# A change to a kernel

A Trainium2 kernel in raw Bass. Each change is traced through the code before it is run; then its result is given, and at the end why.

## The inputs

From the reference program:

~~~python
D_MODEL = 1024
BATCH = 1
SEQ = 512
DEPTH = 1
DEC_BATCH = 8
DEC_SEQ = 4
PAST_LEN = 4096
PAGE_SIZE = 128
MIX_WIDTH = D_MODEL
GROUP_W = MIX_WIDTH // 4
D_FF = 2816
NORM_EPS = 1e-6
A_CONV = 3
A_COLS = 3 * GROUP_W
B_CONV = 31
B_LN_EPS = 1e-5
B_COLS = 2 * GROUP_W
C_HEAD = 64
C_HEADS = GROUP_W // C_HEAD
C_DECAY_LORA = 32
C_A_LORA = 32
C_V_LORA = 16
C_G_LORA = 64
C_GN_EPS = 64e-5
C_COLS = 3 * GROUP_W + C_DECAY_LORA + C_A_LORA + C_G_LORA
POOL_WINDOWS = (2, 4, 8, 16)
POOL_GROUPS = len(POOL_WINDOWS)
POOL_GW = GROUP_W // POOL_GROUPS
POOL_BUF = max(POOL_WINDOWS) - 1
D_COLS = GROUP_W
IN_COLS = A_COLS + B_COLS + C_COLS + D_COLS
kernel_name = 'hymba_style_conv_rwkv7_pool_macaron_decoder_step'
~~~

The reference program's inputs, by name, type and shape:

~~~text
x_prompt: float32 [1, 512, 1024]
x_sample: float32 [8, 4, 1024]
state_conv_a: float32 [1, 8, 2, 256]
state_conv_b: float32 [1, 8, 30, 256]
state_shift_c: float32 [1, 8, 896]
state_wkv_c: float32 [1, 8, 4, 64, 64]
state_pool_d: float32 [1, 8, 15, 256]
ffn1_pre_g: float32 [1, 1024]
ffn1_post_g: float32 [1, 1024]
ffn1_w_gate: float32 [1, 1024, 2816]
ffn1_w_up: float32 [1, 1024, 2816]
ffn1_w_down: float32 [1, 2816, 1024]
mix_pre_g: float32 [1, 1024]
mix_post_g: float32 [1, 1024]
w_in: float32 [1, 1024, 2432]
w_out: float32 [1, 1024, 1024]
a_conv_w: float32 [1, 3, 256]
b_conv_w: float32 [1, 31, 256]
b_conv_b: float32 [1, 256]
b_ln_g: float32 [1, 256]
b_ln_b: float32 [1, 256]
c_mu: float32 [1, 896]
c_w0: float32 [1, 256]
c_w2: float32 [1, 32, 256]
c_a0: float32 [1, 256]
c_a2: float32 [1, 32, 256]
c_g2: float32 [1, 64, 256]
c_v0: float32 [0, 256]
c_v1: float32 [0, 256, 16]
c_v2: float32 [0, 16, 256]
c_k_k: float32 [1, 256]
c_k_a: float32 [1, 256]
c_r_k: float32 [1, 4, 64]
c_ln_g: float32 [1, 256]
c_ln_b: float32 [1, 256]
d_w: float32 [1, 4, 64, 64]
d_scale: float32 [1, 256]
ffn2_pre_g: float32 [1, 1024]
ffn2_post_g: float32 [1, 1024]
ffn2_w_gate: float32 [1, 1024, 2816]
ffn2_w_up: float32 [1, 1024, 2816]
ffn2_w_down: float32 [1, 2816, 1024]
~~~

## The kernel

This version passes the check below. Parts that the changes do not touch are left out, as marked.

~~~python
import numpy as np
from contextlib import ExitStack
import concourse.bass as bass
from concourse import mybir
F32 = mybir.dt.float32
F32R = mybir.dt.float32r
ALU = mybir.AluOpType
ACT = mybir.ActivationFunctionType
MUL, ADD, SUB = ALU.mult, ALU.add, ALU.subtract
P = 128
D = 1024
KD = D // P
NP_, NB, NT = 512, 8, 4
NS = NB * NT
N = NP_ + NS
H = N // 2
HP = NP_ - H
# ... lines 18 to 28 left out
IN_TILES = (16, 12, 13, 10, 11, 14, 15, 17, 18, 6, 7, 8, 9, 4, 5, 0, 1, 2, 3)
NIN = len(IN_TILES)
# ... lines 31 to 41 left out
for _name, _k in (("ident", P), ("ones", P), ("hb", P), ("mask", C + P), ("lev", 6 * C), ("scan", N), ("cnt", 32),
# ... lines 43 to 53 left out
def constants():
    c = np.zeros((P, NCON), np.float32)
    s, t = np.arange(P)[:, None], np.arange(P)[None, :]
    c[:, CCOL["ident"]:][:, :P] = s == t
# ... lines 58 to 81 left out
def program(nc, a, o):
    with ExitStack() as ctx:
        sems = {}
        def S(name):
            if name not in sems:
                sems[name] = ctx.enter_context(nc.semaphore(name))
            return sems[name]
# ... lines 89 to 124 left out
        seven = at("ffn", "seven", [2, 4, 4, H], F32R, offset=TB)
        raw2 = at("ffn", "raw2", [2, KD, P], offset=TB + 32 * 4 * H)
        qb = at("ffn", "qb", [2, N], offset=TB + 32 * 4 * H)
        qq = at("ffn", "qq", [4, H], offset=TB + 32 * 4 * H + 8 * N)
        sums = (at("ffn", "sums0", [4, N], offset=XH), at("ffn", "sums1", [4, N], offset=XH + KD * 4 * N))
        five = (at("ffn", "five0", [H], offset=WH + 7 * 16 * P), at("ffn", "five1", [H], offset=WH + 15 * 16 * P))
# ... lines 131 to 181 left out
        s0t = at("wkv", "s0t", [2, NB, C])
# ... lines 183 to 200 left out
        def pair(n):
            return ps[:, 2 * n:2 * n + 2, 0:H]
# ... lines 203 to 206 left out
        ident, ones, hb = C_("ident"), C_("ones"), C_("hb")
# ... lines 208 to 213 left out
        FFN2 = MIX0 + NIN + KD + 1
        assert FFN_UNITS % 4 == 0 and FFN2 % 4 == 0
        SKIP = MIX0 + NIN
# ... lines 217 to 233 left out
        def product(pe, out, s, order, right_h, right_l, before=None, opens=True, closes=True, parts=(0, 1)):
            for j in order:
                if before:
                    before(j)
                for left, right in ((wh, right_h), (wh, right_l), (wl, right_h)):
                    first, final = left is wh and right is right_h, left is wl
                    for n in parts:
                        last = pe.matmul(out[:, n], left[:, s, j], right[:, j, n * H:n * H + H], start=first and opens and j == order[0],
# ... lines 242 to 245 left out
        def window(t):
            n, j = divmod(t, 3)
            return slice(n * H + (0, P, H - P)[j], n * H + (0, P, H - P)[j] + P)
# ... lines 249 to 253 left out
        def spread_root_pe(pe):
            pe.wait_ge(S("n_rec"), 1)
            for t in range(6):
                k, j = divmod(t, 3)
                wide = P if j < 2 else H - 2 * P
                last = pe.matmul(ps[:, 6 + k, P * j:P * j + wide], st[:, 2, t:t + 1].to_broadcast([P, P]),
                                 ident[:, P - wide:P], start=True, stop=True)
# ... lines 261 to 272 left out
        def part_of(h):
            return slice(H * h, H * h + H)
# ... lines 275 to 285 left out
        def half_spread_pe(pe, n, h, second):
            pe.wait_ge(S("n_rec"), mark(n, h, second) + 1)
            src = st2[:, 3] if second else st[:, 2]
            for j in range(3):
                wide = P if j < 2 else H - 2 * P
                last = pe.matmul(ps[:, 4 + 2 * second + h, P * j:P * j + wide],
                                 src[:, 3 * h + j:3 * h + j + 1].to_broadcast([P, P]), ident[:, P - wide:P], start=True, stop=True)
# ... lines 293 to 301 left out
        def half_rb_act(act, n, h, second):
            act.wait_ge(S("n_spread"), mark(n, h, second) + 1)
            act.activation((rb if second else rbp)[:, part_of(h)], ps[:, 4 + 2 * second + h, 0:H], ACT.Copy,
# ... lines 305 to 544 left out
        def final_dve(dve, leave_half):
# ... lines 546 to 550 left out
            def final_update(h, k):
                dve.wait_ge(S("n_spread"), mark(5, h) + 1)
                dve.scalar_tensor_tensor(tb3[:, k % 3, part_of(h)], f[:, k, part_of(h)], par_("g5", k), ps[:, 4 + h, 0:H], MUL, MUL
# ... lines 554 to 593 left out
        def sum_(n):
            return sums[n // 2][:, :, H + P * (n % 2):H + P * (n % 2) + P]
        def both_sums(n):
            return sums[n][:, :, H:H + 2 * P].rearrange("p k (s n) -> p s k n", s=2)
# ... lines 598 to 605 left out
        def fast_bank(s, n):
            return ps[:, 4 * (s % 2) + n, 0:H]
# ... lines 608 to 650 left out
        def fast_pe(pe, q, g, i, s, dn):
# ... lines 652 to 655 left out
            k1, k2, c1, c2 = slice(0, 4), slice(4, KD), slice(0, H), slice(H, N)
# ... lines 657 to 672 left out
        def fast_copy(act, q, g, i, s, k):
# ... lines 674 to 680 left out
            to = (silu[:, s % 2, 0:H], five[s % 2][:], silu[:, s % 2, H:N], h32[:, s % 2, H:N])[k]
            act.activation(to, fast_bank(s, (0, 1, 0, 0)[k]), ACT.Copy).then_inc(S("f_copy"), 1)
        def fast_first(dve, q, g, i, s):
# ... lines 684 to 686 left out
            dve.tensor_tensor(silu[:, s % 2, 0:H], fast_bank(s, 2), silu[:, s % 2, 0:H], ADD)
        def fast_gate(dve, q, g, i, s):
            n = 16 * q + GROUPS[g][0] - FAST0 + s
            dve.wait_ge(S("f_copy"), i * 8 + (4 * n + 4))
            dve.tensor_tensor(h32[:, s % 2, H:N], h32[:, s % 2, H:N], five[s % 2][:], ADD).then_inc(S("f_part"), 1)
            dve.wait_ge(S("f_done"), i * 14 + (7 * (n + 1) + 6))
            dve.tensor_tensor(silu[:, s % 2, H:N], fast_bank(s, 1), silu[:, s % 2, H:N], ADD).then_inc(S("gate"), 1)
        def fast_hidden(dve, q, g, i, s):
# ... lines 695 to 698 left out
            dve.tensor_tensor(h32[:, s % 2, H:N], silu[:, s % 2, H:N], h32[:, s % 2, H:N], MUL)
            dve.wait_ge(S("f_done"), i * 14 + (7 * (n + 1) + 7))
            dve.wait_ge(S("h_lo"), i * 2 + (FT * q + f0 + s + 1))
            dve.tensor_tensor(h32[:, s % 2, 0:H], silu[:, s % 2, 0:H], fast_bank(s, 0), MUL).then_inc(S("h_mul"), 1)
# ... lines 703 to 802 left out
        def rows_hi_act(act, q, k, u):
            act.wait_ge(S("q_row"), 8 * q + 4 + k + 1)
            act.wait_ge(S("unit_done"), SPL + u)
            act.activation(xh[:, k, 0:H], qb[:, 0, 0:H], ACT.Copy)
            act.activation(xh[:, 4 + k], qb[:, 1], ACT.Copy).then_inc(S("q_act"), 1)
        def rows_lo_dve(dve, q, k):
            dve.wait_ge(S("q_act"), 8 * q + 4 + k + 1)
            dve.tensor_tensor(xl[:, k, 0:H], qb[:, 0, 0:H], xh[:, k, 0:H].bitcast(F32), SUB)
            dve.tensor_tensor(xl[:, 4 + k], qb[:, 1], xh[:, 4 + k].bitcast(F32), SUB).then_inc(S("q_lo"), 1)
        def ffn_pool(pool, q, u0):
            done = S("f_sum")
            for k in range(4):
# ... lines 815 to 817 left out
                b11, b12, b21, b22 = qb[:, 0, 0:H], qb[:, 0, H:N], qb[:, 1, 0:H], qb[:, 1, H:N]
# ... lines 819 to 827 left out
        def ffn_sp(sp, q, u0, begun=0):
            u = u0
            for g, (f0, nf) in enumerate(GROUPS):
                if g:
                    fast_sp(sp, q, g, u)
                    sp.wait_ge(S("f_lo"), 10 + 5 * (16 * q + f0 - FAST0 + nf - 1))
                    for s in range(2):
                        to = raw2[:, s, 0:nf, :].rearrange("p k n -> p (k n)")
                        sp.dma_start(to, a[f"w_d{q}_{g}"][s]).then_inc(S(f"w_full{s}"), 16)
                    sp.wait_ge(S("f_lo"), 10 + 5 * (16 * q + f0 - FAST0 + nf))
                    for s in range(2, KD):
                        load(sp, u, 0, s, a[f"w_d{q}_{g}"][s], nf)
# ... lines 840 to 845 left out
                with sp.Fori(0, 2) as i:
                    for s in range(4):
                        load(sp, u, i, s, a[f"w_d{q}_{g}"][bass.ds(i * 4 + s, 1)].rearrange("a p n -> p (a n)"), nf)
# ... lines 849 to 982 left out
        def ffn_dve(dve, q, u0, n):
# ... lines 984 to 1006 left out
                    split_lo(dve, u + 4, s // 4, s % 4, KD)
                    if s % 2:
                        hidden_dve(dve, q, u, s // 4, f0, 1 + s % 4 // 2)
                        sums_lo_dve(dve, q, s // 2)
                    else:
                        rows_mul_dve(dve, q, s // 2, False)
                u += 2 * nf
                for s in range(KD):
                    split_lo(dve, u, 0, s, nf)
                    if s == 1:
                        hidden_dve(dve, q, u - 2 * nf, 0, f0, nf - 1)
                    if s >= 2:
                        down_dve(dve, q, u, g, s - 2, n)
                    if 2 <= s < 6:
                        rows_lo_dve(dve, q, s - 2)
                    if 1 <= s < 5:
                        rows_mul_dve(dve, q, s - 1, True)
                u += KD
            squares_dve(dve, n, 3)
            def leave_half(h, d):
                if h:
                    unit_done(dve, u - KD, 0, d)
                else:
                    dve.wait_ge(S("half_done"), 4 * (n // 2) + d - 3)
                dve.wait_ge(S("d_out"), 20 * q + 4 + KD + d + 1)
                c = part_of(h)
                dve.tensor_tensor(f[:, d, c], ps[:, 2 * (d - 4) + h, 0:H], f[:, d, c], ADD).then_inc(S("f_half"), 1)
            if n == 5:
                final_dve(dve, leave_half)
            else:
                hand_over_dve(dve, n, u, leave_half)
        def in_pair(m):
            return m if m < 4 else m % 2
        OUT_D, OUT_A = 5, 4
        OUT0 = NIN + 1
        def in_out(eng, m):
            eng.wait_ge(S("in_dve"), m + 1)
        def steps(t, at_, pad):
            return t[..., at_:at_ + NB * (pad + NT)].rearrange("p (b c) -> p b c", c=pad + NT)[:, :, pad:]
        def comp(t):
            return t.rearrange("p (b c) -> p b c", c=NT)
        def pieces(dst, m, at_, pad):
            src = pair(in_pair(m))
            return ((dst[:, pad:pad + H], src[:, 0], rb[:, 0:H]), (dst[:, pad + H:pad + NP_], src[:, 1, 0:HP], rb[:, H:NP_]),
                    (steps(dst, at_, pad), comp(src[:, 1, HP:H]), comp(rb[:, NP_:N])))
        class Chain:
            def __init__(self, eng, name):
                self.eng, self.name, self.n = eng, name, 0
            def __call__(self, ins):
                self.n += 1
                ins.then_inc(S(self.name), 1)
                self.eng.wait_ge(S(self.name), self.n)
        def mixer_sp(sp):
            for m in range(NIN):
                load(sp, MIX0, 0, m, a["w_in"][m], KD)
# ... lines 1062 to 1067 stand in the diff
                    in_out(sp, DD1)
                    ds_ = db[:, :, 527:].rearrange("p i (b c) -> p i b c", c=19)
                    for i in range(2):
                        sp.dma_start(o["o_d"][:, i, 0:15], db[:, i, 512:527]).then_inc(S("out_d"), 16)
                        sp.dma_start(o["o_d"][:, i, 15:].rearrange("p (b c) -> p b c", c=15), ds_[:, i, :, 4:]).then_inc(S("out_d"), 16)
            for m in range(4):
                load(sp, MIX0, 0, OUT0 + m, a["w_out"][m], KD)
            sp.wait_ge(S("au"), 2)
            us = ub[:, :, 514:].rearrange("p i (b c) -> p i b c", c=6)
# ... lines 1077 to 1083 stand in the diff
                sp.dma_start(o["o_b"][:, i, 0:30], zb[:, i, 512:542]).then_inc(S("out"), 16)
                sp.dma_start(o["o_b"][:, i, 30:].rearrange("p (b c) -> p b c", c=30), zs[:, i, :, 4:]).then_inc(S("out"), 16)
            for m in range(4, KD):
                load(sp, MIX0, 0, OUT0 + m, a["w_out"][m], KD)
            sp.wait_ge(S("c_s"), NC_)
            sp.dma_start(o["o_sp"], sfin[:]).then_inc(S("out"), 16)
            sp.wait_ge(S("q10"), 2)
            sp.dma_start(o["o_ss"], s0t[:]).then_inc(S("out"), 16)
        def tap(eng, k, p):
            w = par[:, PCOL["bw"] + 2 * k + p:PCOL["bw"] + 2 * k + p + 1]
            z1 = zb[:, p, k:k + NP_]
            y1 = yb[:, p, 0:NP_]
            if k == 0:
                return eng.tensor_scalar(y1, z1, w, par_("bb", p), MUL, ADD)
            return eng.scalar_tensor_tensor(y1, z1, w, y1, MUL, ADD)
        wide = tmp2[:, 1, 0:NB // 2 * NT * CONVB].rearrange("p (b t k) -> p b t k", b=NB // 2, k=CONVB)
        def windows(eng, n):
            if n >= 8:
                return eng.tensor_scalar(yb[:, n - 8, DT], yb[:, n - 8, DT], par_("bb", n - 8), None, ADD)
            n, what = divmod(n, 2)
            p, h = divmod(n, 2)
            if what == 0:
                z = zb[:, p, 542:].rearrange("p (b c) -> p b c", c=34)[:, 4 * h:4 * h + 4, 0:NT]
                over = bass.AP(z.tensor, z.offset, [list(d) for d in z.ap] + [[1, CONVB]])
                w = par[:, PCOL["bw"] + p:PCOL["bw"] + 2 * CONVB:2].unsqueeze(1).unsqueeze(1)
                return eng.tensor_tensor(wide, over, w.to_broadcast([P, NB // 2, NT, CONVB]), MUL)
            return eng.tensor_reduce(comp(yb[:, p, DT])[:, 4 * h:4 * h + 4], wide, mybir.AxisListType.X, ADD)
        def mixer_pool(pool):
            pool.wait_ge(S("in_sta"), 16)
            pool.wait_ge(S("n_rb"), 5)
            pool.wait_ge(S("h_x_new"), 2 * KD)
            z = lambda name, k, c: stap[:, SCOL[name]:SCOL[name] + 2 * NB * c].rearrange("p (i b c) -> p i b c", i=2, c=c)[:, k]
            pool.memset(pc[:, :, 0:1], 0.0)
            pool.tensor_copy(pc[:, :, 513:].rearrange("p i (b c) -> p i b c", c=5)[:, :, :, 0],
                             stap[:, 0:7 * NB].rearrange("p (i b) -> p i b", b=NB)).then_inc(S("pads"), 1)
            pool.memset(ub[:, :, 0:2], 0.0)
            pool.memset(zb[:, :, 0:30], 0.0)
            for i in range(2):
                pool.tensor_copy(ub[:, i, 514:].rearrange("p (b c) -> p b c", c=6)[:, :, 0:2], z("u", i, 2))
                last = pool.tensor_copy(zb[:, i, 542:].rearrange("p (b c) -> p b c", c=34)[:, :, 0:30], z("z", i, 30))
            last.then_inc(S("pads"), 1)
            in_out(pool, V1)
            s3 = so[:, 0:7 * (1 + NB)].rearrange("p (i c) -> p i c", i=7)
            pool.tensor_copy(s3[:, :, 0:1], pc[:, :, 512:513])
            pool.tensor_copy(s3[:, :, 1:], pc[:, :, 513:].rearrange("p i (b c) -> p i b c", c=5)[:, :, :, 4]).then_inc(S("so"), 1)
            pool.wait_ge(S("xm"), 7)
            pool.wait_ge(S("so"), 1)
            pool.memset(db[:, :, 0:15], 0.0)
            for i in range(2):
                last = pool.tensor_copy(db[:, i, 527:].rearrange("p (b c) -> p b c", c=19)[:, :, 0:15], z("d", i, 15))
            last.then_inc(S("pads"), 1)
            in_out(pool, DD1)
            pool.wait_ge(S("lora"), 6)
            pool.wait_ge(S("pads"), 3)
            pool.tensor_tensor(d1[:, :, 1:], db[:, :, 1:], db[:, :, :-1], ADD).then_inc(S("pool_d"), 1)
            pool.wait_ge(S("pool_d"), 1)
            pool.tensor_tensor(d2[:, :, 3:], d1[:, :, 3:], d1[:, :, 1:-2], ADD).then_inc(S("pool_d"), 1)
            pool.wait_ge(S("pool_d"), 2)
            pool.tensor_tensor(d1[:, 1, 7:], d2[:, 1, 7:], d2[:, 1, 3:-4], ADD).then_inc(S("pool_d"), 1)
            pool.wait_ge(S("pool_d"), 3)
            pool.tensor_tensor(d2[64:P, 1, 15:], d1[64:P, 1, 15:], d1[64:P, 1, 7:-8], ADD).then_inc(S("pool_d"), 1)
            do = Chain(pool, "pool_steps")
            pool.wait_ge(S("pool_d"), 4)
            pool.wait_ge(S("fac"), 2)
            pool.wait_ge(S("out_d"), OUT_D * 16)
            pool.wait_ge(S("out_a"), OUT_A * 16)
            in_out(pool, NIN - 1)
            do(pool.memset(sst[:], 0.0))
            for t in range(4):
                wkv_pool(pool, t, do)
        NSTAGE = 13
        HOPS = {2: "in0", 3: "u0", 4: "s0", 5: "in1", 6: "u1", 7: "s1", 8: "y"}
        BESIDE = {(0, 2): "q0", (0, 3): "q1", (0, 4): "q2", (0, 5): "q3", (0, 6): "q4", (0, 7): "q5", (0, 12): "q6",
                  (1, 2): "q7", (1, 4): "q8", (1, 6): "q9", (1, 7): "w2", (2, 2): "w3", (2, 3): "x0", (2, 5): "x1",
                  (2, 4): "y0", (2, 6): "y1", (3, 3): "y2", (3, 5): "y3", (3, 11): "b_mean", (3, 12): "b_var"}
        STAGES = [(0, 0), (0, 1)]
        for t in range(4):
            for s in range(2, NSTAGE):
                STAGES.append((t, s))
                if t < 3 and s in (8, 9):
# ... lines 1164 to 1170 stand in the diff
            step = BESIDE.get((t, s), "none")
            if step[0] in "qx":
                TURNS[0].append((step[0], int(step[1:])))
            if step in ("b_mean", "b_var"):
                TURNS[0].append(("b", 0 if step == "b_mean" else 1))
        TURNS[0].append(("b", 2))
        def side(name):
            return 1 if name in TURNS[1] else 0
        def bank(name, p):
            return ps[:, 2 * (1 - side(name)) + p]
        def left(pe, name, p):
            if name[0] == "r":
                pe.wait_ge(S(f"r{name[2]}"), 2 * name[1] + p + 1)
            elif name[0] == "q":
                pe.wait_ge(S(f"q{name[1]}"), p + 1)
            elif name[0] == "x":
                pe.wait_ge(S("q10"), name[1] + 1)
            else:
                pe.wait_ge(S(("b_cen", "b_dev", "b_norm")[name[1]]), (2, 1, 2)[name[1]])
        def freed(pe, name, p):
            turns = TURNS[side(name)]
            n = turns.index(name) - 1
            while n >= 0 and turns[n][0] == "x" and turns[n][1] != p:
                n -= 1
            if n >= 0:
                left(pe, turns[n], p)
        def freed_all(pe, k):
            for name in TURNS[1 - k][-2:]:
                for p in range(2):
                    left(pe, name, p)
        def wait_job(eng, t, s, p):
            eng.wait_ge(S("job"), 2 * STAGES.index((t, s)) + p + 1)
        hp = [slice(0, 64), slice(64, P)]
        HC = "p (h c) -> p h c"
        def span(t, c):
            return slice(P * t + C * c, P * t + C * c + C)
        def keys(of, rows, p, t, c):
            return of[p][rows, 2 * P * t + P * c:2 * P * t + P * c + P]
        def rows(c):
            return hp[1 - c]
        def cols(c):
            return slice(C * (1 - c), C * (1 - c) + C)
        def wkv_pe(pe, t, s):
            tok_ = slice(P * t, P * t + P)
            def job(p):
                freed(pe, ("r", t, s), p)
                return bank(("r", t, s), p)
            for p in range(2):
                if s == 0:
                    b = job(p)
                    for c in range(2):
                        pe.transpose(b[:, P * c:P * c + P], keys(hk, slice(0, P), p, t, c), ident)
                    last = pe.transpose(b[:, 2 * P:3 * P], v[:, p, tok_], ident)
                elif s == 1:
# ... lines 1225 to 1230 stand in the diff
                            last = pe.matmul(b[hp[c], C * h:C * h + C], tt_[hp[c], t % 2, p, 1, h], ident[hp[c], C * c:C * c + C],
                                             start=True, stop=True)
                elif s % 2:
                    pe.wait_ge(S(f"r{s - 1}"), 2 * t + p + 1)
                    b = job(p)
                    for h in range(2):
                        for c in range(2):
                            last = pe.matmul(b[hp[c], C * h:C * h + C], nib[hp[c], t % 2, p, h], tt_[hp[c], t % 2, p, 0, h], start=True, stop=True)
                else:
                    pe.wait_ge(S(f"r{s - 1}"), 2 * t + p + 1)
                    b = job(p)
                    for h in range(2):
                        if s < 12:
                            for c in range(2):
                                pe.matmul(b[hp[c], C * h:C * h + C], tt_[hp[c], t % 2, p, 1, h], xx[hp[c], p, h], start=True, stop=True)
                        for c in range(2):
                            last = pe.matmul(b[hp[c], P + C * h:P + C * h + C], xx[hp[c], p, h], tt_[hp[c], t % 2, p, 1, h],
                                             start=True, stop=True)
                last.then_inc(S("job"), 1)
            if s == 1:
                b = [job(h) for h in range(2)]
                for p in range(2):
                    for c in range(2):
                        at_ = (2 * p + 1 - c) * P
                        for h in range(2):
                            last = pe.matmul(b[h][:, at_:at_ + P].rearrange("p (a n) -> p a n", a=2), keys(sk, hp[h], p, t, c),
                                             ar[hp[h], p, :, span(t, c)], start=True, stop=True)
                last.then_inc(S("job"), 2)
            if (t, s) == (0, 1):
                in_out(pe, NIN - 1)
                pe.wait_ge(S("d_out_y"), 2)
            if s == 4:
                if t >= 2:
                    pe.wait_ge(S("c_u"), 2 * (t - 2) + 2)
                for p in range(2):
                    pe.wait_ge(S("ak"), 2 * t + 2)
                    pe.wait_ge(S("r0"), 2 * t + p + 1)
                    for h in range(2):
                        k = P * p + C * h
                        for c in range(2):
                            last = pe.matmul(ps[rows(c), 4 + t % 2, k:k + C], akb[hp[c], p, h], bv[hp[c], t % 2, p, 2, C * h:C * h + C],
                                             start=k == 0, stop=t == 0, skip_group_check=True)
                if t == 0:
                    last.then_inc(S("c_injob"), 1)
        def chain_pe(pe, t, hop):
            if hop == "none":
                return
            k = t % 2
            if hop in ("in0", "in1"):
                c = int(hop[2])
                ch = 2 * t + c
                if ch:
                    pe.wait_ge(S("c_s"), ch)
                    for p in range(2):
# ... lines 1285 to 1296 left out
                for p in range(2):
                    pe.wait_ge(S("r12"), 2 * t + p + 1)
                    for h in range(2):
                        q = P * p + C * h
                        last = pe.matmul(ps[rows(c), 4 + k, 256 + q:256 + q + C], tf[rows(c), p, h],
                                         rhs[rows(c), p, C * h:C * h + C], start=True, stop=True)
                last.then_inc(S("c_ujob"), 1)
            elif hop in ("s0", "s1"):
                c = int(hop[1])
                ch = 2 * t + c
                pe.wait_ge(S("uv"), t + 1)
                pe.wait_ge(S("c_u"), ch + 1)
                for p in range(2):
                    last = pe.matmul(ps[:, 6, P * p:P * p + P], bv[:, k, p, c], uv[:, k, p, c], start=ch == 0 and p == 0, stop=True,
                                     skip_group_check=True)
                last.then_inc(S("c_sjob"), 1)
            else:
                out_pe(pe, t, 1)
        def out_pe(pe, t, c):
            ch, k = 2 * t + c, t % 2
            if c == 0 and t:
                pe.wait_ge(S("y_out"), t)
            if c == 0:
                pe.wait_ge(S("r1"), 2 * t + 2)
            for p in range(2):
                own = slice(P * p + C * c, P * p + C * c + C)
                if ch:
                    pe.matmul(ps[:, 7, own], sst[:, (ch - 1) % 2, p], ar[:, p, 1, span(t, c)], start=p + c == 0, stop=False,
                              skip_group_check=True)
                for h in range(2):
                    last = pe.matmul(ps[hp[h], 7, own], uv[:, k, p, c, C * h:C * h + C], rbk[:, k, p, h, cols(c)],
                                     start=ch == 0 and p == 0, stop=True, skip_group_check=True)
            if c == 1:
                last.then_inc(S("c_yjob"), 1)
        def wkv_act(act, t, s):
            def done(p):
                wait_job(act, t, s, p)
                return bank(("r", t, s), p)
            for p in range(2):
                if s == 0:
                    act.activation(bv[:, t % 2, p].rearrange("p a b -> p (a b)"), done(p)[:, 0:3 * P], ACT.Copy).then_inc(S("r0"), 1)
                if s == 2:
                    act.activation(tt_[:, t % 2, p, 0], done(p)[:, 0:P].rearrange(HC, h=2), ACT.Copy).then_inc(S("r2"), 1)
                if s in (4, 6, 8, 10):
                    act.activation(tt_[:, t % 2, p].rearrange("p k h c -> p (k h c)"), done(p)[:, 0:2 * P], ACT.Copy).then_inc(S(f"r{s}"), 1)
                if s == 12:
                    act.activation(tf[:, p], done(p)[:, P:2 * P].rearrange(HC, h=2), ACT.Copy).then_inc(S("r12"), 1)
        yc = ar[:, :, 0, :]
        def chain_act(act, t, hop):
            k = t % 2
            two = "p (a b) -> p a b"
            if hop in ("in0", "in1"):
                c = int(hop[2])
                act.wait_ge(S("c_injob"), 2 * t + c + 1)
                act.activation(rhs[rows(c)], ps[rows(c), 4 + k, 0:256].rearrange(two, a=2), ACT.Copy).then_inc(S("c_in"), 1)
            if hop in ("u0", "u1"):
                c = int(hop[1])
                act.wait_ge(S("c_ujob"), 2 * t + c + 1)
                act.activation(uv[rows(c), k, :, c], ps[rows(c), 4 + k, 256:512].rearrange(two, a=2), ACT.Copy).then_inc(S("c_u"), 1)
            if hop in ("s0", "s1"):
                ch = 2 * t + int(hop[1])
                act.wait_ge(S("c_sjob"), ch + 1)
                act.wait_ge(S("pool_steps"), 1)
                for h in range(2):
                    dst = sst[hp[h], ch % 2, :, C * h:C * h + C] if ch < NC_ - 1 else sfin[hp[h]]
                    last = act.activation(dst, ps[hp[h], 6, 0:256].rearrange(two, a=2)[:, :, C * h:C * h + C], ACT.Copy)
                last.then_inc(S("c_s"), 1)
            if hop == "y":
                act.wait_ge(S("c_yjob"), t + 1)
                act.activation(yc[:, :, P * t:P * t + P], ps[:, 7, 0:256].rearrange(two, a=2), ACT.Copy).then_inc(S("y_out"), 1)
        def wkv_pool(pool, t, do):
            for s in range(NSTAGE):
                if s == 0:
                    pool.wait_ge(S("r0"), 2 * t + 2)
                    do(pool.tensor_copy(uv[0:64, t % 2, :, 0], bv[0:64, t % 2, :, 2]))
                    do(pool.tensor_copy(uv[64:P, t % 2, :, 1], bv[64:P, t % 2, :, 2]))
                    pool.sem_inc(S("uv"), 1)
                q_pool(pool, BESIDE.get((t, s), "none"), do)
            for c in range(2):
                if t or c:
                    if t:
                        pool.wait_ge(S("c_s"), 2 * t)
                    for p in range(2):
                        do(pool.tensor_scalar(dg[:, p, c], ident, pend[:, p, 2 * t + c:2 * t + c + 1], None, MUL))
                    pool.sem_inc(S("dg"), 1)
        def wkv_dve(dve, t, s, fill):
            def done(p):
                wait_job(dve, t, s, p)
                return bank(("r", t, s), p)
            def scores(u):
                return ps[:, 2:4].rearrange("p h (i c w k) -> p h i c w k", i=2, c=2, w=2)
            def own(u, c, kind):
                return scores(u)[hp[c if kind == "b" else 1 - c], :, :, c, 0]
            hik = "p i h k -> p h i k"
            strict = C_("mask", C).unsqueeze(1).unsqueeze(1)
            if s == 1:
                wait_job(dve, t, s, 1)
                for c in range(2):
                    dve.tensor_tensor(nib[hp[c], t % 2].rearrange(hik), own(t, c, "b"), strict[hp[c]].to_broadcast([64, 2, 2, C]), MUL
                                      ).then_inc(S("near"), 1)
                four = nib[:, t % 2].rearrange("p i h k -> p (i h) k")
                dve.wait_ge(S("near"), 3 * t + 2)
                dve.tensor_tensor(four, four, C_("idc", C).unsqueeze(1).to_broadcast([P, 4, C]), ADD).then_inc(S("near"), 1)
                dve.wait_ge(S("near"), 3 * t + 3)
                dve.tensor_tensor(tt_[:, t % 2, :, 1], nib[:, t % 2], C_("lev", C).unsqueeze(1).unsqueeze(1).to_broadcast([P, 2, 2, C]), MUL
                                  ).then_inc(S("tt1"), 1)
            elif s % 2:
                l = s // 2
                for p in range(2):
                    dve.tensor_tensor(xx[:, p], done(p)[:, 0:P].rearrange(HC, h=2),
                                      C_("lev", C, l * C).unsqueeze(1).to_broadcast([P, 2, C]), MUL).then_inc(S(f"r{s}"), 1)
            if (t, s) == (0, 1) or s == 11 and t < 3:
                u = t if s == 1 else t + 1
                for c in range(2):
                    r = hp[1 - c]
# ... lines 1412 to 1416 left out
            if s % 2 and (s > 1 or t == 0):
                fill(FILL[(t, s)])
# ... lines 1419 to 1424 left out
        def q_pe(pe, step):
# ... lines 1426 to 1429 left out
            for p in range(2):
                if step == "q0":
                    b = job(0, p)
                    for k, src in enumerate((v[:, p, DT], sample(hk, p, 0))):
                        pe.transpose(b[0:NS, P * k:P * k + P], src, ident)
                    for k, src in enumerate((v[:, p, DT], sample(hk, p, 1))):
                        last = pe.matmul(b[NS:2 * NS, P * k:P * k + P], src, ident, start=True, stop=True)
# ... lines 1437 to 1444 left out
                if step == "q3":
                    b = job(3, p)
                    pe.wait_ge(S("in_s0"), 16)
                    for h in range(2):
                        for n in range(NB):
                            own = slice(NP_ + NT * n, NP_ + NT * n + NT)
                            last = pe.matmul(b[hp[h], 0:2 * NS].rearrange("p (k t) -> p k t", k=2)[:, :, NT * n:NT * n + NT],
                                             s0t[hp[h], p, n], ar[hp[h], p, :, own], start=True, stop=True)
                    last.then_inc(S("q_job"), 1)
                if step == "q4":
                    b = job(4, p)
                    pe.wait_ge(S("q_lev"), p + 1)
                    for h in range(2):
                        last = pe.matmul(b[0:NS, NS * h:NS * h + NS], qnlv[0:NS, 0, p, h], ident[0:NS, 0:NS], start=True, stop=True)
# ... lines 1459 to 1471 left out
                if step == "q7":
# ... lines 1473 to 1476 left out
                    pe.matmul(b[0:NS, 0:P], qs0[:, p, 0], ident, start=True, stop=False)
# ... lines 1478 to 1505 left out
            if step == "b_mean":
# ... lines 1507 to 1512 left out
                for p in range(2):
                    for n in range(2):
                        last = pe.matmul(bank(("b", 0), n)[:, 0:H], ones, yb[:, p, n * H:n * H + H], start=p == 0, stop=p == 1)
# ... lines 1516 to 1524 left out
            if step == "b_root":
# ... lines 1526 to 1528 left out
                for t in range(4):
                    pe.matmul(bank(("b", 2), 0)[:, tok(t)], st[:, 2, t:t + 1].to_broadcast([P, P]), ident, start=True, stop=True)
                pe.matmul(bank(("b", 2), 1)[:, 0:NS], st[:, 2, 4:5].to_broadcast([P, P]), ident[:, P - NS:P], start=True, stop=True
                          ).then_inc(S("b_spread"), 1)
        def q_act(act, step):
# ... lines 1534 to 1537 left out
            if step == "y0":
                unit_done(act, MIX0, 0, NIN - 1)
                in_out(act, NIN - 1)
# ... lines 1541 to 1583 left out
        def q_dve(dve, step):
# ... lines 1585 to 1588 left out
            for p in range(2):
# ... lines 1590 to 1603 left out
                if step == "q4":
                    wait_q(dve, 4, p)
                    idb = C_("ident", NS, rows=NS).unsqueeze(1).to_broadcast([NS, 2, NS])
# ... lines 1607 to 1617 left out
                if step == ("x0", "x1")[p]:
                    wait_q(dve, 10, p)
                    for n in range(NB):
                        last = dve.scalar_tensor_tensor(s0t[:, p, n], s0t[:, p, n], pend[:, p, NC_ + n:NC_ + n + 1],
# ... lines 1622 to 1644 left out
        def mixer_pe(pe):
            A, B = pair(2), pair(3)
            ramp_pe(pe, 1, MIX0)
            for m in range(4, NIN):
                split_ready(pe, MIX0, 0, m)
                in_out(pe, {4: 0, 5: 1}.get(m, m - 2))
                product(pe, pair(in_pair(m)), m % 4, range(KD), xh, xl).then_inc(S("unit_done"), 2 if m == NIN - 1 else 1)
                if m in (4, 5, 6):
                    rows = (slice(0, 32), slice(32, 64), slice(64, P))[m - 4]
                    in_out(pe, 3)
                    for p in range(2):
# ... lines 1656 to 1658 left out
                        for n in range(2):
                            last = pe.matmul((A, B)[p][:, n], lora_w[rows, P * p:P * p + P],
                                             (lo if m == 5 else lo2)[rows, n * H:n * H + H], start=True, stop=True)
# ... lines 1662 to 1675 left out
                if m == 10:
                    for p in range(2):
                        pe.wait_ge(S("kk"), p + 1)
                        pe.wait_ge(S("rk"), p + 1)
                        for n in range(2):
                            last = pe.matmul((A, B)[p][:, n], hb, bo[:, p, n * H:n * H + H], start=True, stop=True)
                        last.then_inc(S("bo_sum"), 1)
                if m == 17:
                    pe.wait_ge(S("bonus"), 2)
                    for p in range(2):
                        pe.wait_ge(S("diff"), p + 1)
                        for n in range(2):
                            last = pe.matmul((A, B)[p][:, n], dwbd[:, p], yd[:, p, n * H:n * H + H], start=True, stop=True)
                        last.then_inc(S("d_map"), 1)
            in_out(pe, NIN - 2)
# ... lines 1691 to 1707 left out
            chain_pe(pe, 3, "s0")
# ... lines 1709 to 1720 left out
            for p in range(2):
                for n in range(2):
                    last = pe.matmul(pair(2 + p)[:, n], hb, yc[:, p, n * H:n * H + H], start=True, stop=True)
# ... lines 1724 to 1745 left out
        def spread_pe(pe, big, small, p):
            for t in range(5):
                out, right = (ps[:, big, tok(t)], ident) if t < 4 else (ps[:, small, 0:NS], ident[:, P - NS:P])
# ... lines 1749 to 1752 left out
        def mixer_act(act):
            for m in range(3, NIN + 2):
# ... lines 1755 to 1757 left out
                if m >= 6:
                    split_hi(act, MIX0, 0, m if m < NIN else m + 1, KD, skip=m == NIN - 1)
# ... lines 1760 to 1805 left out
            for hop in ("in0", "u0", "s0", "in1", "u1", "s1", "y"):
# ... lines 1807 to 1826 left out
        def mixer_dve(dve):
# ... lines 1828 to 1833 left out
            def fill(count):
                nonlocal taps
                for _ in range(count):
                    if taps < len(TAPS):
                        k, p = TAPS[taps]
                        if p is None:
                            if k:
                                dve.wait_ge(S("wide"), k)
                            windows(dve, k).then_inc(S("wide"), 1)
                            taps += 1
                            continue
                        if k == 0:
                            dve.wait_ge(S("glu"), p + 1)
                        else:
                            dve.wait_ge(S(f"taps{p}"), k)
                        tap(dve, k, p).then_inc(S(f"taps{p}"), 1)
                        taps += 1
# ... lines 1851 to 1879 left out
            def leave(n):
# ... lines 1881 to 1890 left out
                elif n in (AH0, AH1):
# ... lines 1892 to 1896 left out
                    parts = tuple((dst, dst, r) for dst, _, r in parts)
# ... lines 1898 to 1907 left out
            for m in range(2, NIN + 2):
                if m >= 6:
                    split_lo(dve, MIX0, 0, m if m < NIN else m + 1, KD, skip=m == NIN - 1)
# ... lines 1911 to 1945 left out
                if m == 5:
                    for p in range(2):
                        dve.wait_ge(S("xm"), p + 2)
                        dve.tensor_scalar(ar[:, p, 0], kp[:, p], par_("kk", p), None, MUL).then_inc(S("kkraw"), 1)
                if m == 7:
                    for p in range(2):
                        dve.wait_ge(S("lora_out"), p + 1)
                        do(dve.tensor_tensor_scan(ll[:, p], C_("scan", N), bt[:, p], 0.0, MUL, ADD))
                        dve.tensor_tensor(bt[:, p], ll[:, p], bt[:, p], SUB)
                        l1, l2 = ll[:, p, 0:NP_].rearrange("p (k c) -> p k c", c=C), comp(ll[:, p, DT])
                        dve.tensor_tensor(kh[:, p, 0:NP_].rearrange("p (k c) -> p k c", c=C),
                                          l1[:, :, C - 1:C].to_broadcast([P, NC_, C]), l1, SUB)
                        dve.tensor_tensor(comp(kh[:, p, DT]), l2[:, :, NT - 1:NT].to_broadcast([P, NB, NT]), l2, SUB
                                          ).then_inc(S("dsum"), 1)
                if m == 8:
                    for p in range(2):
                        dve.wait_ge(S("lora_out"), 4)
                        dve.wait_ge(S("xm"), 7)
                        do(dve.tensor_scalar(tmp2[:, p], bh[:, p], par_("ka", p), onemka[:, p:p + 1], MUL, ADD))
                        do(dve.tensor_tensor(kp[:, p], kp[:, p], tmp2[:, p], MUL))
                        dve.scalar_tensor_tensor(bo[:, p], ar[:, p, 1], par_("rk", p), kp[:, p], MUL, MUL).then_inc(S("rk"), 1)
                    dve.wait_ge(S("kk_sum"), 1)
                    dve.tensor_scalar(st[:, 0, 0:20], ps[:, 4, 0:20], 1e-24, None, ALU.max).then_inc(S("kk_max"), 1)
                    dve.wait_ge(S("kk_root"), 1)
                    dve.reciprocal(st[:, 2, 0:20], st[:, 1, 0:20]).then_inc(S("kk_rec"), 1)
                if m == 10:
                    for p in range(2):
                        dve.wait_ge(S("kk_spread"), p + 1)
                        dve.tensor_tensor(ar[:, p, 0, 0:NP_], ps[:, 4 + 2 * p], ar[:, p, 0, 0:NP_], MUL)
                        dve.tensor_tensor(ar[:, p, 0, DT], ps[:, 5 + 2 * p, 0:NS], ar[:, p, 0, DT], MUL).then_inc(S("kk"), 1)
                        dve.wait_ge(S("kk"), p + 1)
                        do(dve.scalar_tensor_tensor(bh[:, p], ar[:, p, 0], -1.0, bh[:, p], MUL, MUL))
                if m == 12:
                    for p in range(2):
                        dve.wait_ge(S("bo_sum"), p + 1)
                        dve.tensor_tensor(halves(bo[:, p]), pair(2 + p), halves(v[:, p]), MUL).then_inc(S("bonus"), 1)
                if m == 12:
                    for p in range(2):
                        dve.wait_ge(S("exps"), 2 * p + 2)
                        dve.tensor_tensor(ar[:, p, 1], ar[:, p, 1], ll[:, p], MUL)
                        do(dve.tensor_tensor(ar[:, p, 0], ar[:, p, 0], bt[:, p], MUL))
                if m == 13:
                    for of, factor in ((sk, kt), (hk, kh)):
                        for p in range(2):
                            blocks = of[p][:, 0:2 * NP_].rearrange("p (t j n) -> p t j n", j=4, n=C)
                            for k, left_ in enumerate((bh, kp)):
                                out = (blocks[:, :, 1:3], blocks[:, :, 0::3])[k]
                                four = "p (t c n) -> p t c n"
                                dve.tensor_tensor(out, left_[:, p, 0:NP_].rearrange(four, c=2, n=C),
                                                  factor[:, p, 0:NP_].rearrange(four, c=2, n=C), MUL)
                                last = dve.tensor_tensor(of[p][:, 2 * NP_ + NS * k:2 * NP_ + NS * k + NS], left_[:, p, DT],
                                                         factor[:, p, DT], MUL)
                            do(last)
                    dve.sem_inc(S("fac"), 2)
# ... lines 2000 to 2006 stand in the diff
                q_dve(dve, BESIDE.get((t, s), "none"))
            q_dve(dve, "b_root")
            for p in range(2):
                dve.wait_ge(S("c_mean"), p + 1)
                dve.scalar_tensor_tensor(halves(yc[:, p]), pair(2 + p), -1.0 / C, halves(yc[:, p]), MUL, ADD).then_inc(S("c_cen"), 1)
            dve.wait_ge(S("c_root"), 1)
            dve.reciprocal(st[:, 2, 0:20], st[:, 1, 0:20]).then_inc(S("c_rec"), 1)
            for n in (4, 5):
                split_y_lo(dve, n)
            for p in range(2):
                g = par_("cg", p)
                dve.wait_ge(S("c_spread"), p + 1)
                dve.scalar_tensor_tensor(yc[:, p, 0:NP_], ps[:, 4 + 2 * p], g, yc[:, p, 0:NP_], MUL, MUL)
                dve.scalar_tensor_tensor(yc[:, p, DT], ps[:, 5 + 2 * p, 0:NS], g, yc[:, p, DT], MUL, MUL).then_inc(S("c_norm"), 1)
                dve.wait_ge(S("c_norm"), p + 1)
                do(dve.scalar_tensor_tensor(mixf[:, 4 + p], yc[:, p], par_("cb", p), bo[:, p], ADD, ADD))
                dve.tensor_tensor(mixf[:, 4 + p], mixf[:, 4 + p], gg[:, p], MUL).then_inc(S("c_y"), 1)
            for n in (6, 7):
                split_y_lo(dve, n)
            for m in range(4):
                if m == 2:
                    split_lo(dve, MIX0, 0, OUT0 + 4 + m, KD)
                if m >= 2:
                    squares_dve(dve, 3, m - 1)
                unit_done(dve, MIX0, 0, OUT0 + m)
                dve.tensor_copy(halves(f[:, m]), pair(m)).then_inc(S("o_out"), 1)
                dve.wait_ge(S("o_out"), m + 1)
                cross_dve(dve, 3, m)
                if m != 2:
                    split_lo(dve, MIX0, 0, OUT0 + 4 + m, KD)
            squares_dve(dve, 3, 3)
            def leave_half(h, d):
                if h:
                    unit_done(dve, MIX0, 0, OUT0 + d)
                else:
                    dve.wait_ge(S("half_done"), 4 + d - 3)
                dve.tensor_copy(f[:, d, part_of(h)], ps[:, 2 * (d - 4) + h, 0:H]).then_inc(S("f_half"), 1)
            hand_over_dve(dve, 3, FFN2, leave_half)
        @block.sync
        def _(sp):
            load(sp, 0, 0, 0, a["w_gu0"][0], KD)
            sp.dma_start(par[:], a["par"]).then_inc(S("in_par"), 16)
            for k in range(1, KD, 2):
                sp.dma_start(x[:, k], a["x"][:, k]).then_inc(S(f"in_x{k}"), 16)
            for s in range(1, 4):
                load(sp, 0, 0, s, a["w_gu0"][s], KD)
            ffn_sp(sp, 0, 0, 1)
            mixer_sp(sp)
            ffn_sp(sp, 1, FFN2)
            for k in range(KD):
                sp.wait_ge(S("y_first"), k + 1)
                sp.dma_start(o["y"][:, k, part_of(0)], x[:, k, part_of(0)]).then_inc(S("out"), 16)
            for k in range(KD):
                if k in BY_POOL:
# ... lines 2061 to 2066 left out
        def _(pe):
# ... lines 2068 to 2076 left out
        def _(pool):
# ... lines 2078 to 2082 left out
        def _(act):
# ... lines 2084 to 2103 left out
        def _(dve):
# ... lines 2105 to 2121 left out
def pack(inp):
# ... lines 2123 to 2127 left out
    for q, n in enumerate(("ffn1", "ffn2")):
        g, u = _tiles(one[n + "_w_gate"]), _tiles(one[n + "_w_up"])
        out[f"w_gu{q}"] = np.ascontiguousarray(np.stack([g, u], 1).reshape(2 * FT, P, D))
        for g, (f0, nf) in enumerate(GROUPS):
            out[f"w_d{q}_{g}"] = _tiles(one[n + "_w_down"][f0 * P:(f0 + nf) * P])
# ... lines 2133 to 2153 left out
    out["s0"] = np.ascontiguousarray(w.transpose(2, 4, 1, 0, 3).reshape(P, 2, NB, C))
# ... lines 2155 to 2165 left out
    sp = r["o_sp"].reshape(2, C, 2, C).transpose(2, 0, 3, 1).reshape(1, 1, 4, C, C)
# ... lines 2167 to 2180 left out
~~~

## The check

Each version is built for the chip and then run in the instruction-level simulator with its race detector on. The run must end, and the outputs must be finite and agree with the reference within bounds. A version can fail by a data race, a semaphore race, a deadlock, NaN or inf, wrong values, a read of memory that it has not written, or a refusal by the build. The simulator fills memory that was never written with NaN and refuses most reads of bytes that still belong to an earlier tile.

## Change 1, to the kernel above

~~~diff
--- before.py
+++ after.py
@@ -1062,6 +1062,8 @@
                 if m == 3:
                     sp.wait_ge(S("n_sum"), 5)
                     sp.dma_start(stap[:], a["sta"]).then_inc(S("in_sta"), 16)
+                if m == 5:
+                    sp.dma_start(s0t[:], a["s0"]).then_inc(S("in_s0"), 16)
                 if m == DD1 + 4:
                     sp.wait_ge(S("so"), 1)
                     sp.dma_start(o["o_shift"], so[:, 0:7 * (1 + NB)].rearrange("p (i c) -> p i c", i=7)).then_inc(S("out_d"), 16)
@@ -1077,7 +1079,6 @@
             for i in range(2):
                 sp.dma_start(o["o_a"][:, i, 0:2], ub[:, i, 512:514]).then_inc(S("out_a"), 16)
                 sp.dma_start(o["o_a"][:, i, 2:].rearrange("p (b c) -> p b c", c=2), us[:, i, :, 4:]).then_inc(S("out_a"), 16)
-            sp.dma_start(s0t[:], a["s0"]).then_inc(S("in_s0"), 16)
             sp.wait_ge(S("glu"), 2)
             zs = zb[:, :, 542:].rearrange("p i (b c) -> p i b c", c=34)
             for i in range(2):
@@ -1164,7 +1165,7 @@
                     STAGES.append((t + 1, s - 8))
         FILL = {(0, 1): 4}
         for t in range(4):
-            FILL.update({(t, s): n for s, n in zip((3, 5, 7, 9, 11), (3, 3, 3, 2, 3) if t < 3 else (4, 3, 3, 3, 0))})
+            FILL.update({(t, s): n for s, n in zip((3, 5, 7, 9, 11), (3, 4, 4, 3, 3) if t == 0 else (3, 3, 3, 2, 3) if t < 3 else (4, 3, 3, 3, 0))})
         TURNS = [[], []]
         for t, s in STAGES:
             TURNS[s >= 2].append(("r", t, s))
@@ -1225,6 +1226,9 @@
                     continue
                 elif s == 2:
                     b = job(p)
+                    if t == 0 and p == 0:
+                        for _ in range(4):
+                            pe.matmul(b[:, 0:H], ident, x[:, 0, 0:H], start=True, stop=True)
                     pe.wait_ge(S("tt1"), t + 1)
                     for h in range(2):
                         for c in range(2):
@@ -2000,7 +2004,7 @@
                 if m == 16:
                     pool_means()
                 if m >= 15:
-                    fill(2 if m < 17 else 3 if m < NIN + 1 else 0)
+                    fill(2 if m < 17 else 3 if m < NIN else 0)
             dve.wait_ge(S("out_d"), OUT_D * 16)
             for t, s in STAGES:
                 wkv_dve(dve, t, s, fill)
~~~

### Trace

1. The hunks in order.
- `mixer_sp`: the DMA `s0t[:] <- a["s0"]`, incrementing `in_s0` by 16, moves from after the `out_a` stores to `m == 5`.
- `FILL`: for t = 0, (3,3,3,2,3) becomes (3,4,4,3,3).
- `wkv_pe`, s == 2: four extra matmuls at t = 0, p = 0 write `b[:, 0:H]` from `ident` and `x[:, 0, 0:H]`.
- `mixer_dve`: `fill(3)` at m = 19 (`m < NIN + 1`) becomes `fill(0)`.

2. Tap count. Does a tap go missing? Before: m = 15..19 give 2+2+3+3+3 = 13, `(0,1)` gives 4, t = 0 gives 14, t = 1 and 2 give 14 each, t = 3 gives 13: total 72. After: 10+4+17+14+14+13 = 72. The expected list is 2*31 = 62 taps plus 10 `windows` steps (0..9), also 72. Nothing is dropped.

3. Tap timing. Running totals before: 17 after (0,1), then 20, 23, 26, 28, 31 at s = 3, 5, 7, 9, 11. After: 14, 17, 21, 25, 28, 31. The lag is three, three, two, one, zero, so it is gone at s = 9. Each tap waits on its predecessor by `dve.wait_ge(S(f"taps{p}"), k)` or `wide`, which are set on the same queue earlier, so no circular wait arises there. `b_mean`, reader of `yb`, is at (3,11), after the totals agree. Could something reuse `tmp2[:, 1]` or `zb` in that window? The printed q steps do not write either; the remaining q lines are left out.

4. Extra matmuls, destination. `("r",0,2)` has s >= 2, so it is in `TURNS[1]`; `bank` gives `ps[:, 2*(1-1)+0]`, bank 0. `freed` finds index 0, n = -1, and waits for nothing. Who used bank 0 last? `in_pair(18)` = 0, so unit 18 wrote banks 0 and 1. PE runs `in_out(pe, NIN - 1)` at (0,1), waiting `in_dve` >= 19, before s = 2. DVE at (0,1) reads `ps[:, 2:4]`, other banks. ACT reads bank 0 for stage 2 only after `job`, which is incremented after the real matmuls. The q and b turns of `TURNS[0]` use banks 2 and 3. No collision is visible.

5. Do the extra matmuls spoil values? H = 272 fp32 is 1088 bytes, inside a 2 KiB bank. The real matmuls of stage 2 have to overwrite columns 0:128; the one printed form uses `start=True`, and the Trainium skill's page on PSUM says such a matmul clears bits over its bank and quadrants and overwrites its own columns. ACT reads `[:, 0:P]` at s == 2. The stage's four blocks (two halves of partitions, two heads) cover all of that. Columns 128..271 are left with junk, and stage 4 writes `P + C*h` afresh before `[:, 0:2*P]` is read. TensorE matmuls complete in program order, as the TensorE page states, so the junk cannot land late.

6. Operands. `ident` is a float32 constant, already multiplied in transposes. `x` is stored directly to `o["y"]` by sync, so it is a residual tile that persists. Its values before the mixer feed `xh` and `xl`; PE has passed `split_ready` for all units, and pool waits `h_x_new` at 2*KD. Is `x[:, 0]` overwritten at that time? The printed writers of the output half come in the hand-over after `w_out`, whose units PE issues later. The exact declaration and update are left out, but shape and engine are legal: K = 128, N = 272, SBUF operands, PSUM output.

7. The `s0t` DMA. Old position: after loads of four `w_out` units and `au` >= 2. New position: after `n_sum` >= 5 at m == 3 and the load of unit 5. Readers: PE at q3 waits `in_s0` >= 16, then DVE at x0/x1 updates `s0t` after `wait_q(dve, 10, p)`, and SP stores `s0t` to `o["o_ss"]` after `q10` >= 2. One increment of 16 serves one wait, so no semaphore ambiguity. The load waits on nothing later, so no deadlock.

8. Who owns those 4096 bytes per partition earlier? `s0t` is in "wkv". Pool waits `out_d`, `out_a` and `in_out(NIN-1)` before `memset(sst)`, which suggests parts of that region share bytes with input buffers. The old DMA was issued without waiting `out_a` or `out_d` completion, so a bare overlap with `ub` or `db` would have raced already. An overlap with a buffer finished before `au` = 2 is not excluded. FFN bytes are finished by the `n_sum` gate that already admits `stap`. The layout lines are left out, so this stays a possible race.

9. Ranking. Counts, banks, semaphores and operands close. The riskiest new access is the early write of `s0t`; `sp.wait_ge(S("n_sum"), 5)` closes it against the FFN, while aliasing with in-projection buffers cannot be settled from printed lines. If it fails, it should be a data race there. A pass is more likely.

Verdict before the run: it passes the check (chance of passing: 66 in 100).

### Result

The version failed with a data race.

~~~text
RaceCondition: Single-core race (core 0)
WRITE(uv_96) without proper synchronization with prior op READ(ub_78) that updates out_a to 48, but this WRITE only waited on out_a >= 0. The prior op is SDMA packets on HWDGE queue of SP (qSPDynamicHW) engines 0,1,2,3,4,5,6,7,8,9,10,11,12,13,14,15 (#105 on engine 0).
Prior Instruction I-399 :  SP DMACopy out=[dt.float32@out_o_a_set+18:[[36, 128], [1, 2]]] in=[dt.float32@ub_78_set+1074:[[1124, 128], [1, 2]]] queue=qSPDynamicHW mode=Copy oob_is_err=True cce_op=AluOpType.bypass single_packet=False ant_dge_precooked=True  update:S[out_a]+=16
Current Instruction I-8196 : ACT Activation wait:S[c_ujob]>=1 out=[dt.float32@uv_96_set+65536:[[1024, 64], [256, 2], [1, 128]]] in=[dt.float32@ps_set+264448:[[4096, 64], [1, 256]], 0, 1, 0] func=ActivationFunctionType.Copy  update:S[c_u]++1
~~~

## Trying a fix

ACT's `u0` write of `uv` races with the SP store that reads `ub`: the store raises `out_a` to 48, but the write waits only for `c_ujob` >= 1, and its order covers `out_a` >= 0. The tiles evidently share bytes. Before the change, the load of `s0t` followed the four `out_a` stores on SP's queue. Within each ring its write came after their reads, so PE's `in_s0` wait in `q3`, at (0, 5), carried that order through `c_ujob` to ACT. Moving the load to `m == 5` cut it. Pool's wait for `OUT_A * 16` reaches ACT only at `s0`. A repair can make the order explicit. PE's `q3` is the place because every later consumer of PE's work regains it, whereas a wait in ACT's `u0` covers fewer.

~~~diff
--- before.py
+++ after.py
@@ -1450,4 +1450,5 @@
                     b = job(3, p)
                     pe.wait_ge(S("in_s0"), 16)
+                    pe.wait_ge(S("out_a"), OUT_A * 16)
                     for h in range(2):
                         for n in range(NB):
~~~

The four stores give exactly 4 * 16 = 64, so the wait proves their reads of `ub` complete before PE goes on to the `u0` job and ACT writes `uv`. No new cycle should arise: PE formerly waited at the same place for a load issued after those stores. The remaining risk is a second race behind this one, from the early `s0t` write; the run had passed that load before it stopped, which makes such a race less likely. Chance of passing: 86 in 100.

The patched version passed the check.

The run confirms the restored order in the simulator; no chip ran the patch. It cures the fault but orders more than needed: `q3` does not read `ub`, yet PE waits there for all four stores, so the overlap of `q3` with them is given up. A wait before ACT's first `uv` write would be narrower. That `q3` precedes `u0` on PE rests partly on left-out lines. No hunk ran alone.

## Why change 1 failed

The deciding rule is that a write must be ordered after the reads of the bytes it replaces. Within one ring, a later packet's write comes after an earlier packet's read, as the Trainium skill's DMA page also says of reading. Engines are unsynchronized, so a chip could store overwritten `ub` values into `o_a`; such damage was not run.

The trace in hindsight. Step 7 followed `in_s0` only as proof that `s0t` had been loaded: "One increment of 16 serves one wait". It never asked what else that wait ordered. Listing the waits on `out_a` would have shown Pool alone among the printed engines.

Step 8 came near by seeing that Pool's waits on `out_d` and `out_a` suggest shared bytes. It then tested only the early write of `s0t`, not later writers such as `uv`. Its inference that an overlap with `ub` or `db` "would have raced already" does not follow: a write queued behind those reads on the same rings is ordered after them. The patched version keeps the early load and passes, so the simulator accepts it.

Step 9 ranked the early write of `s0t` as the riskiest access and placed a failure there; the race was at ACT's write of `uv`, whose lines the diff does not touch. Its claim that "semaphores" close was false, since no wait that orders the `uv` write after the `ub` reads remained. The tap counts of steps 2 and 3 and the bank arithmetic of steps 4 and 5 recount correctly.

To carry over. When a DMA is moved ahead of other DMAs on its queue, list every wait on its semaphore and check whether that wait also proved that the DMAs it now passes had finished reading buffers which are later overwritten.
